# Reordered start-up phase: input statistics, first modulation columns, and the first projection matmuls with their PSUM banks

A Trainium2 kernel in Tile, reviewed for correctness before it was run.

## The reference

~~~python
import math
import jax
import jax.numpy as jnp
from jax import lax
import numpy as np
D_MODEL = 1024
BATCH = 1
SEQ = 512
DEPTH = 1
N_MOD = 6
EPS = 1e-6
GM_CHUNK = 128
GM_HEAD = 128
GM_GROUPS = D_MODEL // GM_HEAD
GM_WIDTH = GM_GROUPS * GM_HEAD
SSM_INNER = 2 * D_MODEL
SSM_HEAD_DIM = 64
SSM_HEADS = SSM_INNER // SSM_HEAD_DIM
SSM_GROUPS = 8
SSM_STATE = 128
SSM_CONV = 4
SSM_CHUNK = 128
CONV_DIM = SSM_INNER + 2 * SSM_GROUPS * SSM_STATE
D_FF = 4 * D_MODEL
IN_SIZES = (GM_WIDTH, GM_WIDTH, SSM_INNER, CONV_DIM, SSM_HEADS, D_MODEL, D_MODEL)
IN_WIDTH = sum(IN_SIZES)
kernel_name = 'hybrid_sgu_ssd_block'
def _split_offsets(sizes):
    offs, acc = [], 0
    for s in sizes[:-1]:
        acc += s
        offs.append(acc)
    return offs
def rms_norm(x, w=None):
    xf = x.astype(jnp.float32)
    y = xf * lax.rsqrt(jnp.mean(jnp.square(xf), axis=-1, keepdims=True) + EPS)
    if w is not None:
        y = y * w.astype(jnp.float32)
    return y.astype(x.dtype)
def gated_group_rms_norm(y, z, w, groups):
    g = y.astype(jnp.float32) * jax.nn.silu(z.astype(jnp.float32))
    gs = g.reshape(*g.shape[:-1], groups, -1)
    gs = gs * lax.rsqrt(jnp.mean(jnp.square(gs), axis=-1, keepdims=True) + EPS)
    return (gs.reshape(g.shape) * w.astype(jnp.float32)).astype(y.dtype)
def sgu_branch(u, v, norm_w, ws, bs):
    b, s, _ = v.shape
    u = jax.nn.gelu(u)
    v = rms_norm(jax.nn.gelu(v), norm_w)
    vc = v.reshape(b, s // GM_CHUNK, GM_CHUNK, GM_GROUPS, GM_HEAD)
    causal = jnp.tril(jnp.ones((GM_CHUNK, GM_CHUNK), dtype=bool))
    ws_c = jnp.where(causal[None], ws, jnp.zeros_like(ws))
    sv = jnp.einsum('gij,bnjgd->bnigd', ws_c, vc) + bs.T[None, None, :, :, None]
    return u * sv.reshape(b, s, GM_WIDTH)
def ssd_scan(xs, dt, A, Bm, Cm):
    b, s, h, p = xs.shape
    g, n = Bm.shape[-2], Bm.shape[-1]
    hpg = h // g
    q = SSM_CHUNK
    nc = s // q
    def to_chunks(t):
        return jnp.swapaxes(t.reshape(b, nc, q, *t.shape[2:]), 0, 1)
    xdt = (xs.astype(jnp.float32) * dt[..., None]).reshape(b, s, g, hpg, p)
    a = (dt * A).reshape(b, s, g, hpg)
    causal = jnp.tril(jnp.ones((q, q), dtype=bool))
    def step(state, inp):
        x_c, a_c, B_c, C_c = inp
        cum = jnp.cumsum(a_c, axis=1)
        cum_t = jnp.moveaxis(cum, 1, -1)
        seg = cum_t[..., :, None] - cum_t[..., None, :]
        decay = jnp.exp(jnp.where(causal, seg, -jnp.inf))
        cb = jnp.einsum('bign,bjgn->bgij', C_c, B_c)
        y_intra = jnp.einsum('bgij,bghij,bjghp->bighp', cb, decay, x_c)
        y_inter = jnp.einsum('bign,bghpn->bighp', C_c, state) * jnp.exp(cum)[..., None]
        last = cum[:, -1]
        w_end = jnp.exp(last[:, None] - cum)
        new_state = state * jnp.exp(last)[..., None, None] + jnp.einsum(
            'bjgn,bjgh,bjghp->bghpn', B_c, w_end, x_c)
        return new_state, y_intra + y_inter
    state0 = jnp.zeros((b, g, hpg, p, n), jnp.float32)
    _, ys = lax.scan(step, state0, (to_chunks(xdt), to_chunks(a),
                                    to_chunks(Bm.astype(jnp.float32)),
                                    to_chunks(Cm.astype(jnp.float32))))
    return jnp.swapaxes(ys, 0, 1).reshape(b, s, h, p)
def ssd_branch(z, xbc, dt_raw, conv_w, conv_b, dt_bias, a_log, d_skip, norm_w):
    b, s, _ = xbc.shape
    xbc = lax.conv_general_dilated(
        xbc, conv_w[:, None, :], window_strides=(1,), padding=[(SSM_CONV - 1, 0)],
        dimension_numbers=('NWC', 'WIO', 'NWC'), feature_group_count=CONV_DIM) + conv_b
    xbc = jax.nn.silu(xbc)
    gn = SSM_GROUPS * SSM_STATE
    xs = xbc[..., :SSM_INNER].reshape(b, s, SSM_HEADS, SSM_HEAD_DIM)
    Bm = xbc[..., SSM_INNER:SSM_INNER + gn].reshape(b, s, SSM_GROUPS, SSM_STATE)
    Cm = xbc[..., SSM_INNER + gn:].reshape(b, s, SSM_GROUPS, SSM_STATE)
    dt = jax.nn.softplus(dt_raw.astype(jnp.float32) + dt_bias.astype(jnp.float32))
    A = -jnp.exp(a_log.astype(jnp.float32))
    y = ssd_scan(xs, dt, A, Bm, Cm)
    y = y + xs.astype(jnp.float32) * d_skip.astype(jnp.float32)[:, None]
    y = y.reshape(b, s, SSM_INNER).astype(z.dtype)
    return gated_group_rms_norm(y, z, norm_w, SSM_GROUPS)
def setup_inputs(seed: int = 0) -> dict:
    key = jax.random.key(seed)
    ks = jax.random.split(key, 22)
    f = jnp.float32
    L = DEPTH
    def nrm(k, shape, fan_in):
        return jax.random.normal(k, shape, f) * (fan_in ** -0.5)
    x = jax.random.normal(ks[0], (BATCH, SEQ, D_MODEL), f)
    c = jax.random.normal(ks[1], (BATCH, D_MODEL), f)
    w_mod = 0.5 * nrm(ks[2], (L, D_MODEL, N_MOD * D_MODEL), D_MODEL)
    b_mod = 0.01 * jax.random.normal(ks[3], (L, N_MOD * D_MODEL), f)
    w_in = nrm(ks[4], (L, D_MODEL, IN_WIDTH), D_MODEL)
    gm_norm_w = 1.0 + 0.05 * jax.random.normal(ks[5], (L, GM_WIDTH), f)
    gm_ws = nrm(ks[6], (L, GM_GROUPS, GM_CHUNK, GM_CHUNK), GM_CHUNK)
    gm_bs = 1.0 + 0.1 * jax.random.normal(ks[7], (L, GM_GROUPS, GM_CHUNK), f)
    conv_w = nrm(ks[8], (L, SSM_CONV, CONV_DIM), SSM_CONV)
    conv_b = 0.01 * jax.random.normal(ks[9], (L, CONV_DIM), f)
    dt0 = jnp.exp(jax.random.uniform(ks[10], (L, SSM_HEADS), f,
                                     minval=math.log(1e-3), maxval=math.log(1e-1)))
    dt_bias = dt0 + jnp.log(-jnp.expm1(-dt0))
    a_log = jnp.log(jax.random.uniform(ks[11], (L, SSM_HEADS), f, minval=1.0, maxval=16.0))
    d_skip = 1.0 + 0.1 * jax.random.normal(ks[12], (L, SSM_HEADS), f)
    ssm_norm_w = 1.0 + 0.05 * jax.random.normal(ks[13], (L, SSM_INNER), f)
    w_branch_gm = nrm(ks[14], (L, GM_WIDTH, D_MODEL), GM_WIDTH)
    w_branch_ssm = nrm(ks[15], (L, SSM_INNER, D_MODEL), SSM_INNER)
    w_out = nrm(ks[16], (L, D_MODEL, D_MODEL), D_MODEL)
    w_ff1 = nrm(ks[17], (L, D_MODEL, D_FF), D_MODEL)
    w_ff2 = nrm(ks[18], (L, D_FF, D_MODEL), D_FF)
    final_norm_w = 1.0 + 0.05 * jax.random.normal(ks[19], (D_MODEL,), f)
    return {'x': x, 'c': c, 'w_mod': w_mod, 'b_mod': b_mod, 'w_in': w_in,
            'gm_norm_w': gm_norm_w, 'gm_ws': gm_ws, 'gm_bs': gm_bs,
            'conv_w': conv_w, 'conv_b': conv_b, 'dt_bias': dt_bias, 'a_log': a_log,
            'd_skip': d_skip, 'ssm_norm_w': ssm_norm_w, 'w_branch_gm': w_branch_gm,
            'w_branch_ssm': w_branch_ssm, 'w_out': w_out, 'w_ff1': w_ff1,
            'w_ff2': w_ff2, 'final_norm_w': final_norm_w}
def reference(x, c, w_mod, b_mod, w_in, gm_norm_w, gm_ws, gm_bs, conv_w, conv_b,
              dt_bias, a_log, d_skip, ssm_norm_w, w_branch_gm, w_branch_ssm, w_out,
              w_ff1, w_ff2, final_norm_w):
    c_act = jax.nn.silu(c)
    offs = _split_offsets(IN_SIZES)
    for l in range(DEPTH):
        mod = (c_act @ w_mod[l] + b_mod[l])[:, None, :]
        sh1, sc1, g1, sh2, sc2, g2 = jnp.split(mod, N_MOD, axis=-1)
        h = rms_norm(x) * (1.0 + sc1) + sh1
        proj = h @ w_in[l]
        u, v, z, xbc, dt_raw, gate_a, gate_b = jnp.split(proj, offs, axis=-1)
        y_a = sgu_branch(u, v, gm_norm_w[l], gm_ws[l], gm_bs[l])
        y_b = ssd_branch(z, xbc, dt_raw, conv_w[l], conv_b[l], dt_bias[l], a_log[l],
                         d_skip[l], ssm_norm_w[l])
        mixed = (jax.nn.sigmoid(gate_a) * (y_a @ w_branch_gm[l])
                 + jax.nn.sigmoid(gate_b) * (y_b @ w_branch_ssm[l]))
        x = x + g1 * (mixed @ w_out[l])
        h2 = rms_norm(x) * (1.0 + sc2) + sh2
        x = x + g2 * (jnp.square(jax.nn.relu(h2 @ w_ff1[l])) @ w_ff2[l])
    return rms_norm(x, final_norm_w)
_drawn_inputs = setup_inputs
def setup_inputs(seed=0):
    import zlib
    import numpy as np
    out = dict(_drawn_inputs(seed))
    spreads = {}
    factors = {'b_mod': 3.513,
     'gm_norm_w': 23.216,
     'gm_bs': 4.868,
     'conv_b': 8.0,
     'd_skip': 6.935,
     'ssm_norm_w': 6.747}
    for name, (base, spread) in spreads.items():
        noise = np.random.default_rng([zlib.crc32(name.encode()), seed]).standard_normal(out[name].shape)
        drawn = base * np.exp(spread * noise) if base else spread * noise
        out[name] = jnp.asarray(drawn.astype(out[name].dtype))
    for name, factor in factors.items():
        out[name] = (out[name] * factor).astype(out[name].dtype)
    return out
~~~

## The kernel before

This version passed the check below.

Parts that the change does not touch are left out, as marked.

~~~python
from contextlib import ExitStack
import concourse.bass as bass
import concourse.tile as tile
from concourse import mybir
from concourse.masks import make_identity
from concourse._compat import with_exitstack
F32 = mybir.dt.float32
F32R = mybir.dt.float32r
AF = mybir.ActivationFunctionType
ALU = mybir.AluOpType
PSUM = bass.MemoryType.PSUM
DRAM = bass.MemoryType.DRAM
P = 128
S = 512
D = 1024
NT = S // P
KB = D // P
DFF = 4096
EPS = 1e-6
NH = 32
MASKED = -30000.0
OU, OV, OZ, OX, OB, OC, ODT, OGA, OGB = 0, 1024, 2048, 4096, 6144, 7168, 8192, 8224, 9248
AHEAD = 2
MOD_PE = 3
POOL_L = {("ga", 0), ("ga", 1), ("gm", 0), ("ga", 2), ("wo", 1, 0), ("wo", 1, 1), ("f1", 0, 0), ("f1", 0, 1)}
NB = 43
@with_exitstack
def hybrid_block(ctx: ExitStack, tc: tile.TileContext, x, c, w_mod, b_mod, w_in, gm_norm_w, gm_ws,
                 gm_bs, conv_w, conv_b, dt_bias, a_log, d_skip, ssm_norm_w, w_branch_gm,
                 w_branch_ssm, w_out, w_ff1, w_ff2, final_norm_w, out):
    nc = tc.nc
    pool = nc.gpsimd
    class InOrder:
        def __init__(self, eng, on):
            self.eng, self.on, self.last = eng, on, None
        def __getattr__(self, name):
            fn = getattr(self.eng, name)
            def call(*a, **k):
                r = fn(*a, **k)
                if self.on and self.last is not None:
                    tc.add_manual_dep(r.ins, self.last.name,
                                      mybir.DependencyInfo(mybir.DependencyClass.NoSync, mybir.DependencyReason.DATA),
                                      reason="order")
                self.last = r.ins
                return r
            return call
    pe, dve, act = InOrder(nc.tensor, True), InOrder(nc.vector, True), InOrder(nc.scalar, True)
    sp = InOrder(nc.sync, True)
    cst = ctx.enter_context(tc.tile_pool(name="cst", bufs=1))
    big = ctx.enter_context(tc.tile_pool(name="big", bufs=1))
    psp = ctx.enter_context(tc.tile_pool(name="psp", bufs=1, space=PSUM))
    drm = ctx.enter_context(tc.tile_pool(name="drm", bufs=1, space=DRAM))
    uid = [0]
    def nm(s):
        uid[0] += 1
        return f"{s}_{uid[0]}"
    def const(shape, name, dt=F32):
        return cst.tile(shape, dt, tag=name, name=name)
    def blk(name, dt=F32, n=512):
        return big.tile([P, n], dt, tag="b", name=nm(name), bufs=NB)
    def small(name, n):
        return big.tile([P, n], F32, tag="sm", name=nm(name), bufs=16)
    def wide(name):
        return big.tile([P, 1024], F32, tag="cr", name=nm(name), bufs=4)
    def rawt(name):
        return big.tile([P, 2048], F32, tag="raw", name=nm(name), bufs=3)
    def whl():
        H = big.tile([P, 1024], F32R, tag="wH", name=nm("wH"), bufs=4)
        L = big.tile([P, 1024], F32R, tag="wL", name=nm("wL"), bufs=4)
        return H, L
    def mm_bank():
        return psp.tile([P, 512], F32, tag="mm", name=nm("mm"), bufs=5)
    def sx_bank():
        return psp.tile([P, 512], F32, tag="sx", name=nm("sx"), bufs=3)
    def mul(o, a, b):
        dve.tensor_tensor(o, in0=a, in1=b, op=ALU.mult)
    def add(o, a, b):
        dve.tensor_tensor(o, in0=a, in1=b, op=ALU.add)
    def stt(o, a, s, b, op0, op1):
        dve.scalar_tensor_tensor(o, in0=a, scalar=s, in1=b, op0=op0, op1=op1)
    def low(L, src, H, eng=None):
        (eng or dve).tensor_tensor(L, in0=src, in1=H.bitcast(F32), op=ALU.subtract)
    def split(src, name):
        H, L = blk(name + "H", F32R), blk(name + "L", F32R)
        act.copy(H, src)
        low(L, src, H)
        return H, L
    mm, tr = pe.matmul, pe.transpose
    pend, unit = [], [0]
    def later(n, fn):
        pend.append((unit[0] + n, fn))
    def tick(n=0.5):
        unit[0] += n
        while True:
            due = [e for e in pend if e[0] <= unit[0]]
            if not due:
                break
            for e in due:
                pend.remove(e)
                e[1]()
    wreq, wpos, wdone = [], {}, {}
    wnext = [0]
    def want(key, views, shape):
        wpos[key] = len(wreq)
        wreq.append((key, views, shape))
    def emit_w(i, after=()):
        if after:
            with tc.issue_after(after[0]):
                return emit_w(i, after[1:])
        key, views, (nk, ncol) = wreq[i]
        leng = pool if key in POOL_L else dve
        raw = rawt("raw")
        rv = raw.rearrange("p (k n) -> p k n", k=nk)
        o = 0
        for v in views:
            n = v.shape[1]
            sp.dma_start(rv[:, :, o:o + n], v.rearrange("(k p) n -> p k n", p=P))
            o += n
        Hs, Ls = [], []
        for j in range(2):
            H, L = whl()
            act.copy(H, raw[:, j * 1024:(j + 1) * 1024])
            low(L, raw[:, j * 1024:(j + 1) * 1024], H, leng)
            Hs.append(H.rearrange("p (k n) -> p k n", n=ncol))
            Ls.append(L.rearrange("p (k n) -> p k n", n=ncol))
        wdone[key] = (Hs, Ls, nk // 2)
    def weight(key, *after):
        i = wpos[key]
        while wnext[0] < min(len(wreq), i + 1 + AHEAD):
            emit_w(wnext[0], after[:1] if wnext[0] == i else after)
            wnext[0] += 1
        Hs, Ls, h = wdone.pop(key)
        def get(k, a, b):
            return Hs[k // h][:, k % h, a:b], Ls[k // h][:, k % h, a:b]
        return get
    def mm3(ps, lh, ll, rh, rl, first, last):
        mm(ps, lhsT=lh, rhs=rh, start=first, stop=False)
        mm(ps, lhsT=lh, rhs=rl, start=False, stop=False)
        mm(ps, lhsT=ll, rhs=rh, start=False, stop=last)
    def projA(ps, w, col, actH, actL, nk=KB, k0=0, first=True, last=True, t0=0, t1=S, halfway=True):
        for k in range(nk):
            if k == 4 and halfway:
                tick()
            lh, ll = w(k, col, col + P)
            mm3(ps[:, t0:t1], lh, ll, actH[k0 + k][:, t0:t1], actL[k0 + k][:, t0:t1],
                first and k == 0, last and k == nk - 1)
    W = w_in[0]
    for h in range(2):
        want(("v1", h), [W[h * 512:(h + 1) * 512, OV + 512:OV + 1024]], (4, 512))
    for j in range(2):
        want(("u", j), [W[:, OU + j * 256:OU + (j + 1) * 256]], (8, 256))
    want(("u", 2), [W[:, OU + 512:OU + 640], W[:, ODT:ODT + P]], (8, 256))
    for kind, j in (("ga", 0), ("ga", 1), ("gm", 0), ("ga", 2), ("gm", 1), ("ga", 3), ("gm", 2), ("gm", 3)):
        if kind == "ga":
            want(("ga", j), [W[:, OGA + j * 256:OGA + (j + 1) * 256]], (8, 256))
        else:
            want(("gm", j), [w_branch_gm[0][:, j * 256:(j + 1) * 256]], (8, 256))
    for g in range(8):
        want(("bc", g), [W[:, OB + g * P:OB + (g + 1) * P], W[:, OC + g * P:OC + (g + 1) * P]], (8, 256))
        want(("xs", g), [W[:, OX + g * 256:OX + (g + 1) * 256]], (8, 256))
        want(("z", g), [W[:, OZ + g * 256:OZ + (g + 1) * 256]], (8, 256))
    for j in range(4):
        want(("gb", j), [W[:, OGB + j * 256:OGB + (j + 1) * 256]], (8, 256))
    for j in range(4):
        for h in (1, 0):
            want(("ssm", j, h), [w_branch_ssm[0][h * D:(h + 1) * D, j * 256:(j + 1) * 256]], (8, 256))
    for n in range(2):
        for h in range(2):
            want(("wo", n, h), [w_out[0][h * 512:(h + 1) * 512, n * 512:(n + 1) * 512]], (4, 512))
    for f in range(2):
        for j in range(8):
            c0 = f * 2048 + j * 256
            want(("f1", f, j), [w_ff1[0][:, c0:c0 + 256]], (8, 256))
        for n in range(2):
            for q in range(4):
                r0 = f * 2048 + q * 512
                want(("f2", f, n, q), [w_ff2[0][r0:r0 + 512, n * 512:(n + 1) * 512]], (4, 512))
    xt = [[blk("x"), blk("x")] for _ in range(NT)]
    def x_load(eng, t, j):
        eng.dma_start(xt[t][j], x[0, t * P:(t + 1) * P, j * 512:(j + 1) * 512])
    crow = const([KB, P], "crow")
    brow = const([16, P], "brow")
    pool.dma_start(brow, b_mod[0, 0:2 * D].rearrange("(r p) -> r p", p=P))
    def mod_load(k):
        raw = rawt("mod").rearrange("p (a k b) -> p a k b", k=8, a=2)
        for j in range(2):
            c0 = j * D + k * P
            sp.dma_start(raw[:, j], w_mod[0][:, c0:c0 + P].rearrange("(k p) n -> p k n", p=P))
        return raw
    C0 = OU + 640
    def start_load(k, eng=sp):
        raw = wide("w0")
        eng.dma_start(raw[:, 0:896], W[k * P:(k + 1) * P, C0:C0 + 896])
        return raw
    for t in (0, 1):
        for j in range(2):
            x_load(act, t, j)
    sp.dma_start(crow, c.rearrange("a (r p) -> (a r) p", p=P))
    modraw = [mod_load(0)]
    for t in (2, 3):
        for j in range(2):
            x_load(sp, t, j)
    ones = const([P, P], "ones")
    dve.memset(ones, 1.0)
    ident = const([P, P], "ident")
    make_identity(nc, ident)
    onesr = const([P, P], "onesr", F32R)
    dve.tensor_copy(onesr, ones)
    sel = const([P, P], "sel")
    pool.affine_select(out=sel, in_=ones, compare_op=ALU.is_ge, fill=0.0, base=-(P - 1),
                       pattern=[[0, P]], channel_multiplier=1)
    startraw = [start_load(0, pool)]
    for k in range(1, KB):
        modraw.append(mod_load(k))
        startraw.append(start_load(k))
    epsc = const([P, 1], "epsc")
    dve.memset(epsc, EPS)
    spinps = sx_bank()
    def spin(n, ps=spinps):
        for _ in range(n):
            mm(ps[:, 0:P], lhsT=ones, rhs=ones, start=True, stop=True)
    def rstd_of(ss, n):
        r = small("rstd", 1)
        act.activation(r, ss, AF.Sqrt, bias=epsc, scale=1.0 / n)
        r2 = small("rstd", 1)
        dve.reciprocal(r2, r)
        return r2
    def sqacc(dst, p):
        act.activation(blk("junk")[:, 0:p.shape[1]], p, AF.Square, accum_out=dst)
    def sumsq(parts):
        accs = small("acc", len(parts))
        for i, p in enumerate(parts):
            sqacc(accs[:, i:i + 1], p)
        ss = small("ss", 1)
        add(ss, accs[:, 0:1], accs[:, 1:2])
        return ss
    spin(5)
    cps = sx_bank()
    tr(out=cps[:, 0:KB], in_=crow, identity=ident[0:KB, 0:KB])
    cact = const([P, KB], "cact")
    act.activation(cact, cps[:, 0:KB], AF.Silu)
    act.activation(small("r", 1), epsc, AF.Sqrt)
    cact32 = const([P, KB, 32], "cact32")
    dve.tensor_copy(cact32, cact.unsqueeze(2).broadcast_to([P, KB, 32]))
    spin(4)
    tr(out=cps[:, 16:32], in_=brow, identity=ident[0:16, 0:16])
    bm = const([P, KB, 2], "bm")
    dve.tensor_copy(bm[:, :, 0], cps[:, 16:24])
    dve.tensor_scalar(bm[:, :, 1], in0=cps[:, 24:32], scalar1=1.0, scalar2=None, op0=ALU.add)
    mrows = {}
    mcol = {}
    def mod_rows(k):
        ps = sx_bank()
        for r in range(2):
            for j in range(4):
                kk = 4 * r + j
                mm(ps[32 * j:32 * (j + 1), 0:256], lhsT=cact32[:, kk, :], rhs=modraw[k][:, :, kk, :],
                   start=r == 0, stop=r == 1, tile_position=(0, 32 * j))
        mrows[k] = blk("mrow")[:, 0:256]
        dve.tensor_copy(mrows[k], ps[:, 0:256])
    def mod_cols(k):
        ps = sx_bank()
        for a in range(2):
            tr(out=ps[:, a * P:(a + 1) * P], in_=mrows[k][:, a * P:(a + 1) * P], identity=ident)
        m = small("mc", 2)
        dve.tensor_reduce(m, in_=ps[:, 0:256].rearrange("p (a j r) -> p a j r", a=2, r=32)[:, :, :, 0],
                          axis=mybir.AxisListType.X, op=ALU.add)
        mcol[k] = small("mc", 2)
        add(mcol[k], m, bm[:, k, :])
    accm = {}
    def mod_acc(k, j0, j1):
        if j0 == 0:
            accm[k] = blk("macc")[:, 0:256]
        a = accm[k].rearrange("p (a b) -> p a b", a=2)
        for j in range(j0, j1):
            if j == 0:
                dve.tensor_scalar(a, in0=modraw[k][:, :, j, :], scalar1=cact[:, 0:1], scalar2=None, op0=ALU.mult)
            else:
                stt(a, modraw[k][:, :, j, :], cact[:, j:j + 1], a, ALU.mult, ALU.add)
    def mod_sum(k):
        ps = sx_bank()
        for a in range(2):
            mm(ps[:, a:a + 1], lhsT=accm[k][:, a * P:(a + 1) * P], rhs=ones[:, 0:1], start=True, stop=True)
        return ps
    def wide_pair(name):
        pair = [big.tile([P, KB, S], F32R, tag=f"hh{i}", name=nm(name), bufs=1) for i in range(2)]
        return pair, [pair[0][:, k, :] for k in range(KB)], [pair[1][:, k, :] for k in range(KB)]
    _, hH, hL = wide_pair("h")
    wstart = {}
    def start_H(k):
        wstart[k] = whl()
        act.copy(wstart[k][0][:, 0:896], startraw[k][:, 0:896])
    def start_L(k):
        H, L = wstart[k]
        dve.tensor_tensor(L[:, 0:896], in0=startraw[k][:, 0:896], in1=H[:, 0:896].bitcast(F32), op=ALU.subtract)
    def xn_t(ps, k, t):
        tr(out=ps[:, t * P:(t + 1) * P], in_=xt[t][k // 4][:, (k % 4) * P:(k % 4 + 1) * P], identity=ident)
    tps = [mm_bank(), mm_bank()]
    xnT = [None] + [blk("xnT") for _ in range(KB - 1)]
    accx = [small("acc", 2) for _ in range(NT)]
    ssx = [small("ss", 1) for _ in range(NT)]
    sqx = [small("sq", 1) for _ in range(NT)]
    rs = [small("rstd", 1) for _ in range(NT)]
    def xstat(t, root=True):
        sqacc(accx[t][:, 0:1], xt[t][0])
        dve.scalar_tensor_tensor(blk("junk"), in0=xt[t][1], scalar=1.0, in1=xt[t][1], op0=ALU.mult, op1=ALU.mult,
                                 accum_out=accx[t][:, 1:2])
        if root:
            xroot(t)
    def xroot(t):
        add(ssx[t], accx[t][:, 0:1], accx[t][:, 1:2])
        act.activation(sqx[t], ssx[t], AF.Sqrt, bias=epsc, scale=1.0 / D)
    def xscale(eng, t, c0, c1):
        o = xt[t][c0 // 512]
        eng.tensor_scalar(o[:, c0 % 512:c0 % 512 + c1 - c0], in0=o[:, c0 % 512:c0 % 512 + c1 - c0], scalar1=rs[t],
                          scalar2=None, op0=ALU.mult)
    def xn(t):
        dve.reciprocal(rs[t], sqx[t])
        xscale(dve, t, 0, 256)
        xn_first(t)
    def xn_first(t):
        for k in range(2):
            o = k * 256 + t % 2 * P
            tr(out=tps[t // 2][:, o:o + P], in_=xt[t][0][:, k * P:(k + 1) * P], identity=ident)
    def mod_act(o, xk, k):
        act.activation(o, xk, AF.Identity, bias=mcol[k][:, 0:1], scale=mcol[k][:, 1:2])
    hf0 = blk("h")
    def act_first(i):
        mod_act(hH[0][:, 256 * i:256 * i + 256], tps[i][:, 0:256], 0)
    def low_first(i):
        c = slice(256 * i, 256 * i + 256)
        xk = tps[i][:, 0:256]
        dve.tensor_scalar(hf0[:, c], in0=xk, scalar1=mcol[0][:, 1:2], scalar2=mcol[0][:, 0:1], op0=ALU.mult,
                          op1=ALU.add)
        low(hL[0][:, c], hf0[:, c], hH[0][:, c])
    def second(i):
        act.copy(xnT[1][:, 256 * i:256 * i + 256], tps[i][:, 256:512])
    spin(10)
    xstat(0)
    xn(0)
    spin(8)
    xstat(1)
    xn(1)
    spin(2)
    mod_rows(0)
    start_H(0)
    spin(4)
    xstat(2, root=False)
    mod_cols(0)
    act_first(0)
    xroot(2)
    vps = [mm_bank() for _ in range(NT)]
    spin(4, vps[2])
    ups = [mm_bank(), sx_bank(), sx_bank()]
    def mains(k, i, banks):
        WH, WL = wstart[k]
        for b in banks:
            w, h = (WL if i == 2 else WH), (hL if i == 1 else hH)[k]
            if b < 4:
                ps, lhsT, rhs = vps[b], h[:, b * P:(b + 1) * P], w[:, 384:896]
            else:
                ps, lhsT, rhs = ups[b - 4], w[:, (b - 4) * P:(b - 3) * P], h
            mm(ps, lhsT=lhsT, rhs=rhs, start=k == 0 and i == 0, stop=k == KB - 1 and i == 1)
    A2, B5, B7 = (0, 1), (2, 3, 5, 6, 4), tuple(range(7))
    mains(0, 0, A2)
    xstat(3)
    xn(2)
    spin(4, vps[2])
    xn(3)
    start_L(0)
    second(0)
    act_first(1)
    mains(0, 0, B5)
    mains(0, 2, A2)
    low_first(0)
    low_first(1)
    second(1)
    mains(0, 2, B5[:2])
    for t in range(NT):
        act.mul(xt[t][1], xt[t][1], rs[t])
    for t in range(NT):
        xscale(dve, t, 256, 512)
    mod_rows(1)
    mains(0, 2, B5[2:])
    mains(0, 1, A2)
    mod_cols(1)
    start_H(1)
    start_L(1)
    hfs = {}
    pool_at = None
    def h_slice(k):
        mod_act(hH[k], xnT[k], k)
        hfs[k] = blk("h")
        if k != 6:
            mod_act(hfs[k], xnT[k], k)
            return pool_at
        at = pool.tensor_scalar(hfs[k], in0=xnT[k], scalar1=mcol[k][:, 1:2], scalar2=mcol[k][:, 0:1], op0=ALU.mult,
                                op1=ALU.add)
        return at.ins
    h_slice(1)
    low(hL[1], hfs[1], hH[1])
    tp = sx_bank()
    for t in range(NT):
        xn_t(tp, 2, t)
    act.copy(xnT[2], tp)
    mains(0, 1, B5)
    start_H(2)
    for k in range(1, KB - 1):
        more = k + 2 < KB
        on_pe = k + 1 < MOD_PE
        mains(k, 0, B7[:2])
        if more:
            tp = sx_bank()
            for t in range(NT):
                xn_t(tp, k + 2, t)
            act.copy(xnT[k + 2], tp)
        mains(k, 0, B7[2:])
        if not on_pe:
            mod_acc(k + 1, 5, KB)
        start_L(k + 1)
        if on_pe:
            mains(k, 2, B7[:2])
            mod_rows(k + 1)
            mains(k, 2, B7[2:])
            mod_cols(k + 1)
            mains(k, 1, B7)
        else:
            mains(k, 2, B7)
            ps = mod_sum(k + 1)
            mcol[k + 1] = small("mc", 2)
            add(mcol[k + 1], ps[:, 0:2], bm[:, k + 1, :])
            mains(k, 1, B7)
        pool_at = h_slice(k + 1)
        if more:
            start_H(k + 2)
            mod_acc(k + 2, 0, 5)
        low(hL[k + 1], hfs[k + 1], hH[k + 1])
    mains(KB - 1, 0, B7)
    for b in B7:
        mains(KB - 1, 2, (b,))
        mains(KB - 1, 1, (b,))
    dve.on = act.on = sp.on = False
    with tc.issue_after(pool_at):
        r1 = const([P, P], "r1")
        pool.memset(r1, 0.0)
        wsr = wide("wsr")
        pool.dma_start(wsr.rearrange("p (g j) -> p g j", j=P), gm_ws[0].rearrange("g i j -> i g j"))
        pool.dma_start(r1[0:8], gm_norm_w[0].rearrange("(r p) -> r p", p=P))
        pool.dma_start(r1[32:48], ssm_norm_w[0].rearrange("(r p) -> r p", p=P))
        pool.dma_start(r1[64:96], conv_b[0].rearrange("(r p) -> r p", p=P))
        r2 = const([P, P], "r2")
        pool.dma_start(r2, conv_w[0].rearrange("t (b p) -> (t b) p", p=P))
        dtb = const([NH, 1], "dtb")
        pool.dma_start(dtb, dt_bias.rearrange("l h -> h l"))
        nega = const([NH, 1], "nega")
        pool.dma_start(nega, a_log.rearrange("l h -> h l"))
        bsb = [blk("bsb"), blk("bsb")]
        for j in range(2):
            pool.dma_start(bsb[j].rearrange("p (g i) -> p g i", i=P),
                           gm_bs[0][4 * j:4 * j + 4].partition_broadcast(P))
        dall = const([P, NH], "dall")
        pool.dma_start(dall, d_skip[0].partition_broadcast(P))
        dcol = const([P, 16], "dcol")
        for j in range(2):
            pool.tensor_copy(dcol[j * 64:(j + 1) * 64, :], dall[j * 64:(j + 1) * 64, j::2])
    wv = [weight(("v1", 0), dve.last, act.last)]
    act.activation(small("r", 1), epsc, AF.Gelu_apprx_tanh)
    vt = []
    for t in range(NT):
        vt.append([blk("v"), None])
        act.activation(vt[t][0], vps[t], AF.Gelu_apprx_tanh)
    uT = [None] * 8
    for j in range(3):
        uT[5 + j] = blk("u")
        act.activation(uT[5 + j], ups[j], AF.Gelu_apprx_tanh)
    vps = [mm_bank() for _ in range(NT)]
    for h in range(2):
        w = weight(("v1", h)) if h else wv[0]
        for k in range(4):
            wh, wl = w(k, 0, 512)
            kk = 4 * h + k
            for t in range(NT):
                mm3(vps[t], hH[kk][:, t * P:(t + 1) * P], hL[kk][:, t * P:(t + 1) * P], wh, wl,
                    kk == 0, kk == KB - 1)
    for t in range(NT):
        vt[t][1] = blk("v")
        act.activation(vt[t][1], vps[t], AF.Gelu_apprx_tanh)
    def v_norm():
        for t in range(NT):
            r = rstd_of(sumsq(vt[t]), D)
            for j in range(2):
                dve.tensor_scalar(vt[t][j], in0=vt[t][j], scalar1=r, scalar2=None, op0=ALU.mult)
    later(0, v_norm)
    tick()
    cols = const([P, 96], "cols")
    wcol = const([P, P], "wcol")
    wsT = []
    def vectors():
        cps = sx_bank()
        tr(out=cps[:, 0:P], in_=r1, identity=ident)
        tr(out=cps[:, P:2 * P], in_=r2, identity=ident)
        dve.tensor_copy(cols, cps[:, 0:96])
        dve.tensor_copy(wcol, cps[:, P:2 * P])
        for j in range(2):
            ps = sx_bank()
            for g in range(4):
                tr(out=ps[:, g * P:(g + 1) * P], in_=wsr[:, (4 * j + g) * P:(4 * j + g + 1) * P],
                             identity=ident)
            wsT.append(blk("wsT"))
            dve.tensor_copy(wsT[j], ps)
    w3 = wsr.rearrange("p (g j) -> p g j", j=P)
    pool.affine_select(out=w3, in_=w3, compare_op=ALU.is_ge, fill=0.0, base=0, pattern=[[0, 8], [-1, P]],
                       channel_multiplier=1)
    grow = drm.tile([4, D], F32, name="grow")
    def small_row(name):
        return blk(name)[0:1, :]
    def mod2(q):
        which, half = divmod(q, 2)
        c0 = (2 + which) * D + half * 512
        acc = [blk("acc"), blk("acc")]
        for j2 in range(2):
            raw = rawt("mod2").rearrange("p (k n) -> p k n", k=4)
            sp.dma_start(raw, w_mod[0][j2 * 512:(j2 + 1) * 512, c0:c0 + 512].rearrange("(k p) n -> p k n", p=P))
            for j in range(4):
                kk = j2 * 4 + j
                a = acc[j % 2]
                if kk < 2:
                    dve.tensor_scalar(a, in0=raw[:, j], scalar1=cact[:, kk:kk + 1], scalar2=None, op0=ALU.mult)
                else:
                    stt(a, raw[:, j], cact[:, kk:kk + 1], a, ALU.mult, ALU.add)
        pool.tensor_tensor(acc[0], in0=acc[0], in1=acc[1], op=ALU.add)
        br = small_row("br")
        sp.dma_start(br, b_mod[0:1, c0:c0 + 512])
        def finish():
            H, L = split(acc[0], "m2")
            later(3, lambda: rows(H, L))
        def rows(H, L):
            ps = sx_bank()
            mm(ps, lhsT=onesr, rhs=H, start=True, stop=False)
            mm(ps, lhsT=onesr, rhs=L, start=False, stop=True)
            stt(br, ps[0:1, :], 1.0 if which == 2 else 0.0, br, ALU.add, ALU.add)
            sp.dma_start(grow[which:which + 1, half * 512:(half + 1) * 512], br)
        later(3, finish)
    yaH, yaL = [None] * 8, [None] * 8
    def spatial(g):
        ps = sx_bank()
        for n in range(NT):
            mm(ps[:, n * P:(n + 1) * P], lhsT=vt[n][g // 4][:, (g % 4) * P:(g % 4 + 1) * P],
                      rhs=wsT[g // 4][:, (g % 4) * P:(g % 4 + 1) * P], start=True, stop=True)
        y = blk("ya")
        bs = bsb[g // 4][:, (g % 4) * P:(g % 4 + 1) * P].unsqueeze(1).broadcast_to([P, NT, P])
# ... lines 552 to 554 left out
        yaH[g], yaL[g] = blk("yaH", F32R), blk("yaL", F32R)
        act.copy(yaH[g], y)
        low(yaL[g], y, yaH[g], pool)
    dtr = const([NH, S], "dtr")
# ... lines 559 to 561 left out
    for j in range(3):
        w = weight(("u", j))
        for b in range(2):
            ps = mm_bank()
            projA(ps, w, b * P, hH, hL)
            if 2 * j + b < 5:
                uT[2 * j + b] = blk("u")
# ... lines 569 to 572 left out
    cumd = drm.tile([NH, S], F32, name="cumd")
    ecumd = drm.tile([NH, S], F32, name="ecumd")
    cumt, dtt = const([P, NT, NH], "cumt"), const([P, NT, NH], "dtt")
    wend, elast = const([P, NT, NH], "wend"), const([P, NT, NH], "elast")
    def dt_phase():
# ... lines 578 to 605 left out
        def to_tok():
            ps = sx_bank()
            for n in range(NT):
                tr(out=ps[:, n * NH:(n + 1) * NH], in_=cum[:, n * P:(n + 1) * P],
                             identity=ident[0:NH, 0:NH])
                tr(out=ps[:, P + n * NH:P + (n + 1) * NH], in_=dt[:, n * P:(n + 1) * P],
                             identity=ident[0:NH, 0:NH])
            dve.tensor_copy(cumt, ps[:, 0:P].rearrange("p (n h) -> p n h", h=NH))
            dve.tensor_copy(dtt, ps[:, P:2 * P].rearrange("p (n h) -> p n h", h=NH))
        def lasts():
            lps = sx_bank()
            mm(lps[:, 0:P], lhsT=sel, rhs=cumt.rearrange("p n h -> p (n h)"), start=True, stop=True)
            lv = lps[:, 0:P].rearrange("p (n h) -> p n h", h=NH)
            dve.tensor_tensor(wend, in0=lv, in1=cumt, op=ALU.subtract)
# ... lines 620 to 627 left out
    for kind, j in (("ga", 0), ("ga", 1), ("gm", 0), ("ga", 2), ("gm", 1), ("ga", 3), ("gm", 2), ("gm", 3)):
        w = weight((kind, j))
        for b in range(2):
            m = 2 * j + b
            ps = mm_bank()
            if kind == "ga":
                projA(ps, w, b * P, hH, hL)
                ga[m] = blk("ga")
                act.activation(ga[m], ps, AF.Sigmoid)
# ... lines 637 to 654 left out
    def decays(g):
        dec, ecum = [], []
        for b in range(2):
# ... lines 658 to 661 left out
            ec = big.tile([P, S], F32, tag="ec", name=nm("ec"), bufs=3)
# ... lines 663 to 675 left out
    def ssd_group(g):
        dec, ecum = decay.pop(g)
        st_ = {}
        def b_tok():
            ps = sx_bank()
            for n in range(3):
                tr(out=ps[:, n * P:(n + 1) * P], in_=st_["B"][:, n * P:(n + 1) * P], identity=ident)
            st_["bt"] = blk("btok")[:, 0:384]
            act.copy(st_["bt"], ps[:, 0:384])
        def scores():
            BT, CT = st_["B"], st_["C"]
            ps = sx_bank()
            for n in range(NT):
                mm(ps[:, n * P:(n + 1) * P], lhsT=BT[:, n * P:(n + 1) * P], rhs=CT[:, n * P:(n + 1) * P],
                          start=True, stop=True)
            for b in range(2):
                v = dec[b].rearrange("p (h i) -> p h i", h=2)
                mul(v, ps.unsqueeze(1).broadcast_to([P, 2, S]), v)
        def x_tok(b):
            h0 = 4 * g + 2 * b
            xs = st_["x", b]
            tp = sx_bank()
            for n in range(NT):
                tr(out=tp[:, n * P:(n + 1) * P], in_=xs[:, n * P:(n + 1) * P], identity=ident)
            xd, xw = blk("xd"), blk("xw")[:, 0:384]
            mul(xd.rearrange("p (n h d) -> p n h d", n=NT, h=2), tp.rearrange("p (n h d) -> p n h d", n=NT, h=2),
                dtt[:, :, h0:h0 + 2].unsqueeze(3).broadcast_to([P, NT, 2, 64]))
            pool.tensor_tensor(xw.rearrange("p (n h d) -> p n h d", n=3, h=2),
# ... lines 704 to 706 left out
        def states(b):
            h0 = 4 * g + 2 * b
            us = sx_bank()
            for n in range(3):
                mm(us[:, n * P:(n + 1) * P], lhsT=st_["bt"][:, n * P:(n + 1) * P],
                          rhs=st_["xw", b][:, n * P:(n + 1) * P], start=True, stop=True)
            st = blk("st")[:, 0:384]
            dve.tensor_copy(st[:, 0:P], us[:, 0:P])
# ... lines 715 to 720 left out
        def intra(b):
            ia = sx_bank()
            for n in range(NT):
                for j in range(2):
                    mm(ia[j * 64:(j + 1) * 64, n * P:(n + 1) * P],
                              lhsT=st_["xd", b][:, n * P + j * 64:n * P + (j + 1) * 64],
                              rhs=dec[b][:, j * S + n * P:j * S + (n + 1) * P], start=True, stop=True)
            y = st_["x", b]
            k = 2 * g + b
            stt(y, y, dcol[:, k:k + 1], ia, ALU.mult, ALU.add)
        def inter(b):
            it = sx_bank()
            for n in range(1, NT):
                mm(it[:, n * P:(n + 1) * P], lhsT=st_["s", b][:, (n - 1) * P:n * P],
                          rhs=st_["C"][:, n * P:(n + 1) * P], start=True, stop=True)
            y, e = st_["x", b], ecum[b]
            mul(e[:, P:], it[:, P:], e[:, P:])
# ... lines 738 to 744 left out
        def norm():
            H, L = st_["q"]
            ps = sx_bank()
            mm(ps, lhsT=onesr, rhs=H, start=True, stop=False)
            mm(ps, lhsT=onesr, rhs=L, start=False, stop=True)
            ri = st_["z", 0]
            act.activation(ri, ps, AF.Sqrt, bias=epsc, scale=1.0 / 256)
# ... lines 752 to 757 left out
        for b in range(2):
            ps = mm_bank()
            projA(ps, w, b * P, hH, hL)
            st_["BC"[b]] = conv(ps, 16 + 8 * b + g)
            tick()
        w = weight(("xs", g))
        for b in range(2):
            ps = mm_bank()
            projA(ps, w, b * P, hH, hL)
            st_["x", b] = conv(ps, 2 * g + b)
            later(1, [b_tok, scores][b])
# ... lines 769 to 773 left out
        for b in range(2):
            ps = mm_bank()
            projA(ps, w, b * P, hH, hL)
            st_["z", b] = blk("zs")
            act.activation(st_["z", b], ps, AF.Silu)
# ... lines 779 to 794 left out
    for j in range(4):
        w = weight(("gb", j))
        for b in range(2):
            ps = mm_bank()
            projA(ps, w, b * P, hH, hL)
            gb.append(blk("gb"))
            sig = act.activation(gb[-1], ps, AF.Sigmoid).ins
# ... lines 802 to 806 left out
    for i in range(8):
        act.copy(y0H[i], yb[i])
        low(y0L[i], yb[i], y0H[i])
    ybH[0:8], ybL[0:8] = y0H, y0L
    mH, mL = [], []
    for j in range(4):
        pss = [mm_bank(), mm_bank()]
        for h in (1, 0):
            w = weight(("ssm", j, h))
            for b in range(2):
                projA(pss[b], w, b * P, ybH, ybL, k0=8 * h, first=h == 1, last=h == 0)
        for b in range(2):
            m = 2 * j + b
            mul(gb[m], pss[b], gb[m])
            add(gb[m], gb[m], pa[m])
            H, L = split(gb[m], "mx")
# ... lines 823 to 844 left out
    def norm2(t):
        ss = small("ss", 1)
        add(ss, ss2[:, t, 0:1], ss2[:, t, 1:2])
        r = rstd_of(ss, D)
        xn = [blk("xn2"), blk("xn2")]
        for n in range(2):
            stt(xn[n], x1[t][n], r, sc2row[n], ALU.mult, ALU.mult)
            (dve if n or t == 3 else pool).tensor_tensor(xn[n], in0=xn[n], in1=sh2row[n], op=ALU.add)
        return xn
    def to_h2(t, xn):
        tsl = slice(t * P, (t + 1) * P)
        for n in range(2):
            ps = sx_bank()
            for j in range(4):
                tr(out=ps[:, j * P:(j + 1) * P], in_=xn[n][:, j * P:(j + 1) * P], identity=ident)
            o = (slice(None), slice(4 * n, 4 * n + 4), tsl)
            pv = ps.rearrange("p (k i) -> p k i", i=P)
            act.copy(h2Hw[o], pv)
            dve.tensor_tensor(h2Lw[o], in0=pv, in1=h2Hw[o].bitcast(F32), op=ALU.subtract)
    def wo_mm(ps, ws, k, t):
        wh, wl = ws[k // 4](k % 4, 0, 512)
        mm3(ps, mH[k][:, t * P:(t + 1) * P], mL[k][:, t * P:(t + 1) * P], wh, wl, k == 0, k == KB - 1)
    ws = [weight(("wo", 0, h)) for h in range(2)]
    pss = [mm_bank(), mm_bank(), mm_bank(), sx_bank()]
    for k in range(KB):
        for t in range(NT):
# ... lines 871 to 885 left out
    def hidden(ps):
# ... lines 887 to 889 left out
        H, L = split(r, "a")
# ... lines 891 to 914 left out
    for f in range(2):
# ... lines 916 to 936 left out
        for n in range(2):
            pss = [mm_bank() for _ in range(NT)] if n == 0 else [mm_bank()] + [sx_bank() for _ in range(3)]
            lastn = f == 1 and n == 1
            if lastn:
                pss.append(mm_bank())
            for qp in range(2):
# ... lines 943 to 949 left out
                for k, (t, i, c0, c1) in steps:
# ... lines 951 to 954 left out
                    if tail and k == 7:
                        resid2(t, n, pss[i], True, c0, c1)
                        if c1 == 512:
                            finish(t, 2 if c0 == 0 else 3)
# ... lines 959 to 961 left out
_INS = ['x', 'c', 'w_mod', 'b_mod', 'w_in', 'gm_norm_w', 'gm_ws', 'gm_bs', 'conv_w', 'conv_b', 'dt_bias',
        'a_log', 'd_skip', 'ssm_norm_w', 'w_branch_gm', 'w_branch_ssm', 'w_out', 'w_ff1', 'w_ff2', 'final_norm_w']
_OUTS = [((1, 512, 1024), 'float32')]
def kernel(**inputs):
# ... lines 966 to 969 left out
    from concourse.bass_utils import run_bass_kernel_spmd as _run
    nc = _bacc.Bacc("TRN2", target_bir_lowering=False, num_devices=1)
    arrays, args = {}, []
    for name in _INS:
        a = _np.ascontiguousarray(inputs[name])
        arrays[f"in_{name}_dram"] = a
        args.append(nc.dram_tensor(f"in_{name}_dram", a.shape, _mybir.dt.from_np(a.dtype), kind="ExternalInput").ap())
    for i, (shape, dtype) in enumerate(_OUTS):
        dt = _mybir.dt.from_np(_np.dtype(dtype))
        args.append(nc.dram_tensor(f"out_{i}_dram", shape, dt, kind="ExternalOutput").ap())
    with _tile.TileContext(nc) as tc:
        hybrid_block(tc, *args)
    r = _run(nc, [arrays], core_ids=[0])
    got = tuple(r.results[0][f"out_{i}_dram"] for i in range(len(_OUTS)))
    return got[0]
~~~

## The change

The change reorganises the start of the block so that TensorE reaches real projection matmuls sooner and runs fewer filler matmuls. The modulation row matmuls are split from their PSUM evacuation (`mod_rows` and `mod_copy`), and the statistics of token tiles 2 and 3 are brought forward. The banks of the first pass are visited in a new order, `first`, that suits the release of the two transpose banks. Slice 2 of the modulation moves from TensorE to VectorE (`MOD_PE = 2`), and the transposes of slice 2 are pulled forward between matmuls of slice 0.

~~~diff
--- before.py
+++ after.py
@@ -20,9 +20,9 @@
 NH = 32
 MASKED = -30000.0
 OU, OV, OZ, OX, OB, OC, ODT, OGA, OGB = 0, 1024, 2048, 4096, 6144, 7168, 8192, 8224, 9248
 AHEAD = 2
-MOD_PE = 3
+MOD_PE = 2
 POOL_L = {("ga", 0), ("ga", 1), ("gm", 0), ("ga", 2), ("wo", 1, 0), ("wo", 1, 1), ("f1", 0, 0), ("f1", 0, 1)}
 NB = 43
 @with_exitstack
 def hybrid_block(ctx: ExitStack, tc: tile.TileContext, x, c, w_mod, b_mod, w_in, gm_norm_w, gm_ws,
@@ -255,14 +255,15 @@
             for j in range(4):
                 kk = 4 * r + j
                 mm(ps[32 * j:32 * (j + 1), 0:256], lhsT=cact32[:, kk, :], rhs=modraw[k][:, :, kk, :],
                    start=r == 0, stop=r == 1, tile_position=(0, 32 * j))
-        mrows[k] = blk("mrow")[:, 0:256]
-        dve.tensor_copy(mrows[k], ps[:, 0:256])
+        mrows[k] = (blk("mrow")[:, 0:256], ps)
+    def mod_copy(k):
+        dve.tensor_copy(mrows[k][0], mrows[k][1][:, 0:256])
     def mod_cols(k):
         ps = sx_bank()
         for a in range(2):
-            tr(out=ps[:, a * P:(a + 1) * P], in_=mrows[k][:, a * P:(a + 1) * P], identity=ident)
+            tr(out=ps[:, a * P:(a + 1) * P], in_=mrows[k][0][:, a * P:(a + 1) * P], identity=ident)
         m = small("mc", 2)
         dve.tensor_reduce(m, in_=ps[:, 0:256].rearrange("p (a j r) -> p a j r", a=2, r=32)[:, :, :, 0],
                           axis=mybir.AxisListType.X, op=ALU.add)
         mcol[k] = small("mc", 2)
@@ -300,14 +301,12 @@
     accx = [small("acc", 2) for _ in range(NT)]
     ssx = [small("ss", 1) for _ in range(NT)]
     sqx = [small("sq", 1) for _ in range(NT)]
     rs = [small("rstd", 1) for _ in range(NT)]
-    def xstat(t, root=True):
+    def xstat(t):
         sqacc(accx[t][:, 0:1], xt[t][0])
         dve.scalar_tensor_tensor(blk("junk"), in0=xt[t][1], scalar=1.0, in1=xt[t][1], op0=ALU.mult, op1=ALU.mult,
                                  accum_out=accx[t][:, 1:2])
-        if root:
-            xroot(t)
     def xroot(t):
         add(ssx[t], accx[t][:, 0:1], accx[t][:, 1:2])
         act.activation(sqx[t], ssx[t], AF.Sqrt, bias=epsc, scale=1.0 / D)
     def xscale(eng, t, c0, c1):
@@ -324,10 +323,8 @@
             tr(out=tps[t // 2][:, o:o + P], in_=xt[t][0][:, k * P:(k + 1) * P], identity=ident)
     def mod_act(o, xk, k):
         act.activation(o, xk, AF.Identity, bias=mcol[k][:, 0:1], scale=mcol[k][:, 1:2])
     hf0 = blk("h")
-    def act_first(i):
-        mod_act(hH[0][:, 256 * i:256 * i + 256], tps[i][:, 0:256], 0)
     def low_first(i):
         c = slice(256 * i, 256 * i + 256)
         xk = tps[i][:, 0:256]
         dve.tensor_scalar(hf0[:, c], in0=xk, scalar1=mcol[0][:, 1:2], scalar2=mcol[0][:, 0:1], op0=ALU.mult,
@@ -336,22 +333,28 @@
     def second(i):
         act.copy(xnT[1][:, 256 * i:256 * i + 256], tps[i][:, 256:512])
     spin(10)
     xstat(0)
+    xroot(0)
     xn(0)
     spin(8)
     xstat(1)
+    xroot(1)
+    mod_rows(0)
     xn(1)
-    spin(2)
-    mod_rows(0)
     start_H(0)
-    spin(4)
-    xstat(2, root=False)
+    xstat(2)
+    xstat(3)
+    xroot(2)
+    mod_copy(0)
+    xn(2)
     mod_cols(0)
-    act_first(0)
-    xroot(2)
+    xroot(3)
+    xn(3)
+    mod_act(hH[0][:, 0:256], tps[0][:, 0:256], 0)
+    mod_act(hH[0][:, 256:512], tps[1][:, 0:256], 0)
+    start_L(0)
     vps = [mm_bank() for _ in range(NT)]
-    spin(4, vps[2])
     ups = [mm_bank(), sx_bank(), sx_bank()]
     def mains(k, i, banks):
         WH, WL = wstart[k]
         for b in banks:
@@ -360,30 +363,27 @@
                 ps, lhsT, rhs = vps[b], h[:, b * P:(b + 1) * P], w[:, 384:896]
             else:
                 ps, lhsT, rhs = ups[b - 4], w[:, (b - 4) * P:(b - 3) * P], h
             mm(ps, lhsT=lhsT, rhs=rhs, start=k == 0 and i == 0, stop=k == KB - 1 and i == 1)
-    A2, B5, B7 = (0, 1), (2, 3, 5, 6, 4), tuple(range(7))
-    mains(0, 0, A2)
-    xstat(3)
-    xn(2)
-    spin(4, vps[2])
-    xn(3)
-    start_L(0)
+    B7 = tuple(range(7))
+    first = (2, 3, 0, 1, 5, 6, 4)
+    mains(0, 0, first[:2])
     second(0)
-    act_first(1)
-    mains(0, 0, B5)
-    mains(0, 2, A2)
     low_first(0)
+    second(1)
     low_first(1)
-    second(1)
-    mains(0, 2, B5[:2])
+    mains(0, 0, first[2:])
     for t in range(NT):
         act.mul(xt[t][1], xt[t][1], rs[t])
     for t in range(NT):
         xscale(dve, t, 256, 512)
     mod_rows(1)
-    mains(0, 2, B5[2:])
-    mains(0, 1, A2)
+    mod_copy(1)
+    mains(0, 2, first[:4])
+    tp = sx_bank()
+    for t in range(NT):
+        xn_t(tp, 2, t)
+    mains(0, 2, first[4:])
     mod_cols(1)
     start_H(1)
     start_L(1)
     hfs = {}
@@ -397,14 +397,12 @@
         at = pool.tensor_scalar(hfs[k], in0=xnT[k], scalar1=mcol[k][:, 1:2], scalar2=mcol[k][:, 0:1], op0=ALU.mult,
                                 op1=ALU.add)
         return at.ins
     h_slice(1)
+    act.copy(xnT[2], tp)
+    mod_acc(2, 0, 5)
     low(hL[1], hfs[1], hH[1])
-    tp = sx_bank()
-    for t in range(NT):
-        xn_t(tp, 2, t)
-    act.copy(xnT[2], tp)
-    mains(0, 1, B5)
+    mains(0, 1, first)
     start_H(2)
     for k in range(1, KB - 1):
         more = k + 2 < KB
         on_pe = k + 1 < MOD_PE
@@ -420,8 +418,9 @@
         start_L(k + 1)
         if on_pe:
             mains(k, 2, B7[:2])
             mod_rows(k + 1)
+            mod_copy(k + 1)
             mains(k, 2, B7[2:])
             mod_cols(k + 1)
             mains(k, 1, B7)
         else:
~~~

## The check

The check is the build for the chip, then a run in the instruction-level simulator with its race detector on. The run must end, and the outputs must be finite and agree with the reference within bounds. The ways it can end:

A. it passes
B. a data race: two accesses to the same memory (SBUF, PSUM or DRAM) that nothing orders, a PSUM bank conflict among them
C. a semaphore race: a wait that different increments can meet, or an increment or clear that is not ordered with a wait and can change what the wait sees
D. deadlock or hang: instructions wait on each other for ever, whether the build finds the cycle, the simulator stops, or the run times out
E. NaN or inf turns up in an output or on the way
F. wrong values: finite, but they differ from the reference by more than the check allows
G. a read of memory that was never written or still holds another tile's data, or an access out of bounds
H. the build refuses the kernel: no space, an operand or instruction that the hardware rules do not allow, or a check of the builder such as low-precision accumulation
I. the chip stops the program with an error

## The review, before the run

**PSUM budget.** `mm_bank` has 5 slots and `sx_bank` has 3, each one bank, so all eight banks are allocated. PE, DVE and ACT are all `InOrder(..., True)` here; `dve.on = act.on = sp.on = False` comes only after the slice loop. Code order on each engine is therefore a scheduling dependency.

**`mm` slots: safe.**
- `tps[0]` and `tps[1]` hold two slots, and `mains(0, 0, first[:2])` takes two more for `vps[2]` and `vps[3]`.
- `vps[0]` takes the fifth. `vps[1]` and `ups[0]` then need the `tps` banks.
- The last readers of those banks are `mod_act(hH[0]...)`, `second` and `low_first`. None of them waits on the later matmuls.

**`sx` slots: least trusted.**
1. `spinps` ends with `spin(8)` and `cps` ends with the `bm` writes.
2. `mod_rows(0)` takes a bank that `mod_copy(0)` frees. `mod_cols(0)` takes one that its `tensor_reduce` frees.
3. `mains(0, 0, first[2:])` visits banks 0, 1, 5, 6, 4. Banks 5 and 6 are `ups[1]` and `ups[2]`, both `sx` tiles. They accumulate until k = 7 and are read by the Gelu after the loop. From here two of the three slots are held and one is left.
4. `mod_rows(1)` takes the last slot and `mod_copy(1)` frees it. This is fine.
5. The new `tp = sx_bank()` with `xn_t(tp, 2, t)` takes the last slot again. Its only reader is `act.copy(xnT[2], tp)`.
6. `mod_cols(1)` then calls `sx_bank()`. Its first transpose needs a slot, and the only one that can come free is `tp`'s.
7. `act.copy(xnT[2], tp)` stands after `h_slice(1)`, and ACT is held to code order. `h_slice(1)` runs `mod_act(hH[1], xnT[1], 1)`, whose bias and scale are `mcol[1]`. `mod_cols(1)` produces `mcol[1]`.

This is a cycle: the `mod_cols(1)` transpose waits for `tp` to be released. That release waits for `act.copy(xnT[2], tp)`, which waits for `mod_act(..., 1)`. That waits for `mcol[1]`, which waits for the `mod_cols(1)` transpose.

No reordering breaks it. PE order fixes `tp` before the `mod_cols(1)` transposes and banks 5 and 6 before both. ACT order fixes the copy after the activations. The scheduler has no spare `sx` slot, so it should report the deadlock while building.

The old code allocated `tp` after `h_slice(1)`, when the `mod_cols(1)` bank had already been reduced. The loop body is also safe, because there `act.copy(xnT[k + 2], tp)` follows its transposes directly and precedes `mod_sum`.

**Other places checked.**
- `mrows[k]` now carries the PSUM tile. `mod_copy` runs before `mod_cols` for k = 0 and k = 1, so no unwritten row is read.
- With `MOD_PE = 2`, `on_pe` is false for every k ≥ 1. Slice 2 gets `mod_acc(2, 0, 5)` before the loop and `mod_acc(k + 1, 5, KB)` at k = 1, so all eight terms are present once.
- `raw` has 3 slots. `modraw[0]` and `modraw[1]` are freed by `mod_rows`, and `modraw[2]` by the second `mod_acc`. The in-order SP loads can proceed.
- `xroot(t)` precedes `xn(t)` for all four tiles, so `rs[t]` is valid before `xscale`.
- Each accumulator bank still starts at k = 0, i = 0, and stops at k = 7, i = 1. All seven banks appear in `first`, and `first[:4]` plus `first[4:]` covers the i = 2 pass once.
- Numerics: slice 2 is now summed on VectorE in fp32, the method already used for later slices.
- Data and PSUM races: Tile generates the semaphores, and no access bypasses it.

The repair is to evacuate `tp` on ACT before `h_slice(1)`, or to allocate it after `mod_cols(1)` has been reduced.

Chances: A 4%, B 1%, C 0%, D 92%, E 0%, F 1%, G 1%, H 1%, I 0%.

Forecast: D.

## The result

The version deadlocked.

~~~text
DeadlockException: Deadlock detected!
Tile sx_81_322 (needed by I-323, InstMatmult from kernel.py::39) is waiting for a slot of tag 'sx' of pool 'psp' (bufs=3); all of that tag's slots are held by sx_76_276, sx_77_277, sx_80_314.
Tile mod_19_122 (needed by I-123, InstDMACopy from kernel.py::39) is waiting for a slot of tag 'raw' of pool 'big' (bufs=3); all of that tag's slots are held by mod_13_107, mod_15_112, mod_17_117.
If the tiles on a line above must be live at the same time, raise bufs= for their tag or give some of them another tag.
  line 979, in kernel: with _tile.TileContext(nc) as tc:
~~~

## The repair

A later version passed the same check. Against the failing version:

~~~diff
--- before.py
+++ after.py
@@ -376,35 +376,35 @@
         act.mul(xt[t][1], xt[t][1], rs[t])
     for t in range(NT):
         xscale(dve, t, 256, 512)
     mod_rows(1)
     mod_copy(1)
     mains(0, 2, first[:4])
     tp = sx_bank()
     for t in range(NT):
         xn_t(tp, 2, t)
+    act.copy(xnT[2], tp)
     mains(0, 2, first[4:])
     mod_cols(1)
     start_H(1)
     start_L(1)
     hfs = {}
     pool_at = None
     def h_slice(k):
         mod_act(hH[k], xnT[k], k)
         hfs[k] = blk("h")
         if k != 6:
             mod_act(hfs[k], xnT[k], k)
             return pool_at
         at = pool.tensor_scalar(hfs[k], in0=xnT[k], scalar1=mcol[k][:, 1:2], scalar2=mcol[k][:, 0:1], op0=ALU.mult,
                                 op1=ALU.add)
         return at.ins
     h_slice(1)
-    act.copy(xnT[2], tp)
     mod_acc(2, 0, 5)
     low(hL[1], hfs[1], hH[1])
     mains(0, 1, first)
     start_H(2)
     for k in range(1, KB - 1):
         more = k + 2 < KB
         on_pe = k + 1 < MOD_PE
         mains(k, 0, B7[:2])
         if more:
~~~

## Which parts matter

Each of these was run through the same check:

- only the part of the repair at lines 385 to 385 (from `mains(0, 2, first[4:])`) of the failing version: deadlocked, as before
- only the part of the repair at lines 401 to 401 (from `act.copy(xnT[2], tp)`) of the failing version: was refused by the build ("  line 978, in kernel: with _tile.TileContext(nc) as tc:")

## Why

**The fault.** The change moves the slice-2 transposes between two parts of `mains(0, 2, ...)`, ahead of `mod_cols(1)`. Their evacuation, `act.copy(xnT[2], tp)`, stays behind `h_slice(1)`. The tag `sx` has three slots.

**Code order of holders and waiter.**
1. `mains(0, 0, first[2:])` first writes banks 5 and 6, which are `ups[1]` and `ups[2]`. They accumulate until slice 7 and are read only by the Gelu after the loop.
2. `mod_rows(1)` takes the third slot and `mod_copy(1)` gives it back.
3. `tp = sx_bank()` and `xn_t(tp, 2, t)` take that slot again.
4. `mod_cols(1)` calls `sx_bank()`. Its first transpose is the waiter.
5. `h_slice(1)` reads `mcol[1]`.
6. `act.copy(xnT[2], tp)` is the last reader of `tp`.

**The tile numbers agree.** `ups` makes two `sx` tiles in a row, 76 and 77. The next names drawn are 78 (the bank of `mod_rows(1)`), 79 (`mrow`), 80 (`tp`) and 81 (the bank of `mod_cols(1)`). The tool says `sx_81_322` waits while `sx_76_276, sx_77_277, sx_80_314` hold the slots.

**The cycle.** The transpose of `mod_cols(1)` waits for `tp` to be released. The release waits for the ACT copy. `act` is an `InOrder` wrapper, so that copy comes after the `mod_act` calls of `h_slice(1)`. Those need `mcol[1]`, which `mod_cols(1)` produces. PE order keeps `tp` ahead of `mod_cols(1)`, so the scheduler cannot swap them.

**The second line of the message.** Counting names from the eight `x` tiles, `mod_9`, `mod_11`, `mod_13`, `mod_15`, `mod_17` and `mod_19` are `modraw[0]` to `modraw[5]`. The load of `modraw[5]` waits while `modraw[2]` to `modraw[4]` hold `raw`. `modraw[2]` is freed only after `mod_acc(2, 5, KB)` in the loop. That stands on DVE behind the `tensor_reduce` of `mod_cols(1)`, so this wait follows from the first. The repair leaves `raw` alone and the later version passed.

**The repair.** It is one move: the copy goes directly after the slice-2 transposes. On ACT it now precedes `start_H(1)` and both `mod_act` calls. It needs the slice-2 transposes and work that stands earlier in engine order, none of which depends on `mod_cols(1)`. The slot comes free and the wait ends. This is a cure, because the circular dependence is gone.

The runs of parts show that both halves are needed. With the early copy added and the late one kept, the kernel deadlocked as before, because the late copy still reads `tp` and keeps its slot. With only the late copy removed, the build refused the kernel. Nothing then writes `xnT[2]`, which the loop's `h_slice(k + 1)` reads at k = 1. The printed line does not give the reason, so this link is a reading of the code.

**What did not have to change.** `MOD_PE = 2`, the split of `mod_rows` and `mod_copy`, the moved `xstat` and `xroot` calls, and the order `first` all remain in the version that passed.

**What is not settled.** The tool suggests raising `bufs=`. Five `mm` and three `sx` slots already fill the eight banks, so a fourth `sx` slot would cost an `mm` slot (not run). Placing the copy just before `h_slice(1)`, after `mod_cols(1)` in the code, also breaks the cycle on paper (not run).

## On a chip

No program came out of the build, so nothing reached a chip. The circular wait lies in the code's own order and slot counts; a program that kept both would wait for ever, and the Trainium skill page "Debugging Trainium Hangs" lists an unsatisfiable set of dependencies or semaphore waits as a cause of kernel hangs. No run on a chip is shown.

## The review in hindsight

The review was right in letter and cause. The deciding step was to count `sx` slots after `mains(0, 0, first[2:])`: "From here two of the three slots are held and one is left." It then followed the release of `tp` along ACT's order to `h_slice(1)` and back through `mcol[1]` to `mod_cols(1)`. The three holders in the message are the three tiles it named.

It did not foresee the second wait, on `raw`. It wrote "The in-order SP loads can proceed" for the `raw` slots, having noted that `modraw[2]` is freed "by the second `mod_acc`". That `mod_acc` stands on DVE behind the blocked `tensor_reduce`, so inside this deadlock the loads could not all proceed. Without the `sx` cycle the statement holds, as the passing version shows.

Its first suggested repair, evacuating `tp` on ACT before `h_slice(1)`, covers the move that passed. It did not say that the late copy must also go, which the run of parts showed to matter. Its second suggestion, allocating `tp` after `mod_cols(1)` has been reduced, was not run, although the earlier version, with `tp` after `h_slice(1)`, passed.

## What to carry to other kernels

When the first write of a PSUM tile is moved earlier, check whether its last reader must move as well, and check every allocation of the same tag that now falls between the two. Count the slots that long accumulations hold; the remainder is the true depth for short-lived tiles. Where an engine is held to code order, follow the releasing instruction back through everything ahead of it on that engine, and make sure none of that needs the waiting tile, directly or through another engine. Adding an early read does not free a slot while a later read remains.
